# A change to a kernel

A Trainium2 kernel in Tile. Each change is traced through the code before it is run; then its result is given, and at the end why.

## The inputs

From the reference program:

~~~python
D_MODEL = 1024
BATCH = 1
SEQ = 1024
DEPTH = 1
GRID_W = 64
CTX_LEN = 256
HEAD_DIM = 64
ATTN_HEADS = 8
ATTN_KV_HEADS = 2
GQA_GROUP = ATTN_HEADS // ATTN_KV_HEADS
RET_HEADS = 8
ATTN_WIDTH = ATTN_HEADS * HEAD_DIM
KV_WIDTH = ATTN_KV_HEADS * HEAD_DIM
RET_WIDTH = RET_HEADS * HEAD_DIM
MIX_WIDTH = ATTN_WIDTH + RET_WIDTH
IN_PROJ_WIDTH = ATTN_WIDTH + 2 * KV_WIDTH + 4 * RET_WIDTH
SPLITS = (ATTN_WIDTH, ATTN_WIDTH + KV_WIDTH, ATTN_WIDTH + 2 * KV_WIDTH,
          ATTN_WIDTH + 2 * KV_WIDTH + RET_WIDTH, ATTN_WIDTH + 2 * KV_WIDTH + 2 * RET_WIDTH,
          ATTN_WIDTH + 2 * KV_WIDTH + 3 * RET_WIDTH)
FFN_HIDDEN = -(-8 * D_MODEL // (3 * 256)) * 256
N_MOD = 6
QBLOCK = 128
RET_CHUNK = 128
ROPE_BASE = 10000.0
ATTN_SCALE = HEAD_DIM ** -0.5
EPS = 1e-6
kernel_name = 'hybrid_gqa_retention_dit_block'
_drawn_inputs = setup_inputs
def setup_inputs(seed: int = 0) -> dict:
    key = jax.random.key(seed)
    ks = jax.random.split(key, 18)
    D = D_MODEL
    nrm = lambda k, shape: jax.random.normal(k, shape, jnp.float32)
    w = lambda k, shape, fan_in, g=1.0: nrm(k, shape) * (g * fan_in ** -0.5)
    gain = lambda k, shape: 1.0 + 0.05 * nrm(k, shape)
    gammas = 1.0 - 2.0 ** (-5.0 - jnp.arange(RET_HEADS, dtype=jnp.float32))
    base = jnp.log(-jnp.log(gammas))
    return {
        'x': nrm(ks[0], (BATCH, SEQ, D)),
        'c': nrm(ks[1], (BATCH, D)),
        'ctx': nrm(ks[2], (BATCH, CTX_LEN, D)),
        'c_ctx': nrm(ks[3], (D,)),
        'w_mod': w(ks[4], (DEPTH, D, N_MOD * D), D, 0.5),
        'b_mod': 0.02 * nrm(ks[5], (DEPTH, N_MOD * D)),
        'g_pre_mix': gain(ks[6], (DEPTH, D)),
        'g_post_mix': gain(ks[7], (DEPTH, D)),
        'g_pre_ffn': gain(ks[8], (DEPTH, D)),
        'g_post_ffn': gain(ks[9], (DEPTH, D)),
        'w_in': w(ks[10], (DEPTH, D, IN_PROJ_WIDTH), D),
        'q_norm_g': gain(ks[11], (DEPTH, HEAD_DIM)),
        'k_norm_g': gain(ks[12], (DEPTH, HEAD_DIM)),
        'ret_decay_fwd': base + 0.1 * nrm(ks[13], (DEPTH, RET_HEADS)),
        'ret_decay_bwd': base + 0.1 * nrm(ks[14], (DEPTH, RET_HEADS)),
        'w_out': w(ks[15], (DEPTH, MIX_WIDTH, D), MIX_WIDTH),
        'w_ffn_in': w(ks[16], (DEPTH, D, 2 * FFN_HIDDEN), D),
        'w_ffn_out': w(ks[17], (DEPTH, FFN_HIDDEN, D), FFN_HIDDEN),
    }
def setup_inputs(seed=0):
    import zlib
    import numpy as np
    out = dict(_drawn_inputs(seed))
    spreads = {}
    factors = {'g_post_mix': 3.746,
     'g_pre_ffn': 2.991,
     'g_post_ffn': 3.8,
     'q_norm_g': 8.0,
     'k_norm_g': 8.0}
    for name, (base, spread) in spreads.items():
        noise = np.random.default_rng([zlib.crc32(name.encode()), seed]).standard_normal(out[name].shape)
        drawn = base * np.exp(spread * noise) if base else spread * noise
        out[name] = __import__('jax').numpy.asarray(drawn.astype(out[name].dtype))
    for name, factor in factors.items():
        out[name] = (out[name] * factor).astype(out[name].dtype)
    return out
~~~

## The kernel

This version passes the check below. Parts that the changes do not touch are left out, as marked.

~~~python
import math
from contextlib import ExitStack
from itertools import chain, islice
import numpy as np
import concourse.bass as bass
import concourse.tile as tile
from concourse import mybir
from concourse._compat import with_exitstack
F32 = mybir.dt.float32
F32R = mybir.dt.float32r
AF = mybir.ActivationFunctionType
ALU = mybir.AluOpType
AX = mybir.AxisListType
PSUM = bass.MemoryType.PSUM
DRAM = bass.MemoryType.DRAM
P = 128
D = 1024
KT = D // P
N_LAT = 1024
N_CTX = 256
LT = N_LAT // P
CT = N_CTX // P
AT = LT + CT
HD = 64
HA = 8
KV = 2
HR = 8
NIN = 2816
# ... lines 29 to 38 stand in the diff
    cst[i, C_ID + i] = 1.0
    cst[i, C_SW + (i + HD) % P] = 1.0
    cst[:, C_POS + 0] = i + 1
    cst[:, C_POS + 1] = P - i
    cst[:, C_POS + 2] = P - 1 - i
    cst[:, C_POS + 3] = i
    cst[:, C_POS + 4:C_POS + 6] = 1.0
    cst[i[:4], C_S2 + i[:4] % 2] = 1.0
    return cst
# ... lines 48 to 55 stand in the diff
    col = np.broadcast_to(np.arange(GRID_W)[None, :], (rows, GRID_W)).reshape(-1).astype(np.float32)
    nf = HD // 4
    inv = np.power(np.float32(10000.0), (-np.arange(nf, dtype=np.float32) / np.float32(nf))).astype(np.float32)
    ang = np.concatenate([row[:, None] * inv, col[:, None] * inv], axis=-1).astype(np.float32)
    c, s = np.cos(ang), np.sin(ang)
    tab = np.concatenate([c, c, -s, s], axis=-1).astype(np.float32)
    return np.ascontiguousarray(tab.reshape(LT, P, 2 * HD).transpose(1, 0, 2))
def weave(*streams):
    live = [[g, n, 0] for g, n in streams]
    while live:
        s = min(live, key=lambda z: z[2] / z[1])
        try:
            next(s[0])
            s[2] += 1
        except StopIteration:
            live.remove(s)
class Later:
    def __init__(self):
        self.now, self.todo = 0, []
    def after(self, steps, fn, *args):
        self.todo.append((self.now + steps, fn, args))
    def step(self, n=1):
# ... lines 78 to 80 left out
        for _, fn, args in due:
            fn(*args)
@with_exitstack
def hybrid_block(ctx: ExitStack, tc, x, c, cx, c_ctx, w_mod, b_mod, g_pre_mix, g_post_mix,
# ... lines 85 to 87 left out
    V, S, G, T = nc.vector, nc.scalar, nc.gpsimd, nc.tensor
    def f(ap):
        return ap.bitcast(F32)
    def h3(ap):
        return ap.rearrange("p (h d) -> p h d", d=HD)
    def row(ap, n):
        return ap.rearrange("(o h) -> o h", o=1).broadcast_to([P, n])
    def split(hi, lo, src, hi_eng):
        if hi_eng is S:
            S.copy(out=hi, in_=src)
        else:
            hi_eng.tensor_copy(out=hi, in_=src)
        V.tensor_tensor(out=lo, in0=src, in1=f(hi), op=ALU.subtract)
    def mm3(acc, ah, al, bh, bl, first, last):
        T.matmul(acc, lhsT=ah, rhs=bh, start=first, stop=False)
        T.matmul(acc, lhsT=ah, rhs=bl, start=False, stop=False)
        T.matmul(acc, lhsT=al, rhs=bh, start=False, stop=last)
    dram = ctx.enter_context(tc.tile_pool(name="dram", bufs=1, space=DRAM))
    d_p = dram.tile([N_LAT + N_CTX, NIN], F32, name="d_p")
    d_r = dram.tile([N_LAT, 512], F32, name="d_r")
    d_x = dram.tile([N_LAT, D], F32, name="d_x")
    const = ctx.enter_context(tc.tile_pool(name="const", bufs=1))
    small = ctx.enter_context(tc.tile_pool(name="small", bufs=2))
    ident = const.tile([P, P], F32, name="ident")
    mhalf = const.tile([P, HA], F32, name="mhalf")
    V.memset(mhalf, -0.5)
    ab = const.tile([P, 2, KT], F32, name="ab")
    gate = [const.tile([P, D], F32, name=f"gate{i}") for i in range(2)]
    gp = ctx.enter_context(tc.tile_pool(name="gp", bufs=4))
    mT = {}
    kvs = ExitStack()
# ... lines 119 to 127 stand in the diff
    nc.scalar.dma_start(out=cst, in_=cst_d)
    V.tensor_copy(out=ident, in_=cst[:, C_ID:C_ID + P])
    sel = bc.tile([P, 2, P], F32R, name="sel")
    V.tensor_copy(out=sel, in_=cst[:, :2 * P].rearrange("p (a b) -> p a b", b=P))
    identr, SW = sel[:, 0, :], sel[:, 1, :]
    pos = cst[:, C_POS:C_POS + 6]
    ones2 = cst[:, C_POS + 4:C_POS + 6]
    onesf = bc.tile([P, P], F32, name="onesf")
    V.memset(onesf, 1.0)
    ps = ctx.enter_context(tc.tile_pool(name="ps", bufs=4, space=PSUM))
    ps1 = ExitStack()
    pp = ps1.enter_context(tc.tile_pool(name="pp1", bufs=4, space=PSUM))
    def sbank(dt=F32):
        return ps.tile([P, 512], dt, tag="s", name="sb")
    def rsqrt_mean(dst, ssq, n, w):
        V.tensor_scalar(out=ssq, in0=ssq, scalar1=1.0 / n, scalar2=EPS, op0=ALU.mult, op1=ALU.add)
        G.tensor_tensor(out=dst, in0=ssq, in1=mhalf[:, 0:w], op=ALU.pow)
    ph1 = ExitStack()
    hp = ph1.enter_context(tc.tile_pool(name="hp", bufs=1, side="right"))
    hT = [hp.tile([P, 2, KT, P], F32R, name=f"hT{t}") for t in range(AT)]
# ... lines 148 to 153 left out
    for r0, n, src in ((64, 8, c), (72, 8, c_ctx), (0, 48, b_mod), (48, 8, g_pre_mix), (56, 8, g_pre_ffn)):
        nc.sync.dma_start(out=vec_r[r0:r0 + n, :], in_=src.rearrange("(r p) -> r p", p=P))
    bk = sbank()
    T.transpose(out=bk[:, 0:80], in_=vec_r, identity=ident[:80, :80])
    vec = bc.tile([P, 80], F32, name="vec")
    V.tensor_copy(out=vec, in_=bk[:, 0:80])
    bmod = vec[:, 0:48]
    sc = bc.tile([P, KT, 2], F32, name="sc")
    sc4 = bc.tile([P, KT, 4], F32R, name="sc4")
    S.activation(out=sc, in_=vec[:, 64:80].rearrange("p (w k) -> p k w", w=2), func=AF.Silu)
    split(sc4[:, :, 0:2], sc4[:, :, 2:4], sc, V)
    wm_r = w_mod.rearrange("(k p) n -> p k n", p=P)
    a0 = bc.tile([P, KT, 2], F32, name="a0")
    b0 = bc.tile([P, KT, 2], F32, name="b0")
    def modulation(blk):
        mb = sbank()
        for k in range(0, KT, 2):
            wt = xp.tile([P, 2, 512], F32, tag="x", name="wm")
            nc.sync.dma_start(out=wt, in_=wm_r[:, k:k + 2, blk * 512:(blk + 1) * 512])
            for i in range(2):
                h = wp.tile([P, 512], F32R, tag="whi", name="wmh")
                l = wp.tile([P, 512], F32R, tag="wlo", name="wml")
                split(h, l, wt[:, i, :], S)
                T.matmul(mb[0:4, :], lhsT=sc4[:, k + i, :], rhs=h, start=(k + i == 0), stop=False)
                T.matmul(mb[0:4, :], lhsT=sc4[:, k + i, :], rhs=l, start=False, stop=(k + i == KT - 1))
        mr = hw.tile([4, 512], F32, tag="ht", name="mr")
        S.copy(out=mr, in_=mb[0:4, :])
        mt = sbank()
        for i in range(4):
            T.matmul(mt[:, 2 * i:2 * i + 2], lhsT=mr[:, i * P:(i + 1) * P], rhs=cst[0:4, C_S2:C_S2 + 2], start=True, stop=True)
        k0 = (blk % 2) * 4
        dst = (b0 if blk < 2 else a0)[:, k0:k0 + 4, :]
        V.tensor_tensor(out=dst, in0=mt[:, 0:8].rearrange("p (k w) -> p k w", w=2),
                        in1=bmod[:, blk * 4:blk * 4 + 4].unsqueeze(2).broadcast_to([P, 4, 2]), op=ALU.add)
        if blk >= 2:
            V.tensor_scalar(out=dst, in0=dst, scalar1=1.0, scalar2=None, op0=ALU.add)
            V.tensor_tensor(out=dst, in0=dst, in1=vec[:, 48 + k0:52 + k0].unsqueeze(2).broadcast_to([P, 4, 2]), op=ALU.mult)
# ... lines 191 to 194 left out
    def prep_norm(xn):
        jk = hw.tile([P, KT, P], F32, tag="ht", name="jk")
        ss = small.tile([P, 2], F32, tag="ss0", name="ss0")
        S.activation(out=jk.rearrange("p k n -> p (k n)"), in_=xn, func=AF.Square, accum_out=ss[:, 0:1])
        rsqrt_mean(ss[:, 1:2], ss[:, 0:1], D, 1)
        V.tensor_scalar(out=xn, in0=xn, scalar1=ss[:, 1:2], scalar2=None, op0=ALU.mult)
    def prep(t, xn):
        ht = hw.tile([P, KT, P], F32, tag="ht", name="ht")
        wi = 0 if t < LT else 1
        for b in range(2):
            tb = sbank()
            for i in range(4):
                k = b * 4 + i
                T.transpose(out=tb[:, i * P:(i + 1) * P], in_=xn[:, k * P:(k + 1) * P], identity=ident)
            for i in range(4):
                k = b * 4 + i
                S.activation(out=ht[:, k, :], in_=tb[:, i * P:(i + 1) * P], func=AF.Identity,
                             scale=a0[:, k, wi:wi + 1], bias=b0[:, k, wi:wi + 1])
        split(hT[t][:, 0], hT[t][:, 1], ht, V)
    rawp = None
    def load_group(c0, n):
        hi, lo = [], []
        for kt in range(KT):
            if rawp is not None:
                raw = rawp.tile([P, 512], F32, tag="raw", name="raw")
                nc.sync.dma_start(out=raw[:, :n], in_=w_in[kt * P:(kt + 1) * P, c0:c0 + n])
            elif kt % 2 == 0:
                two = xp.tile([P, 2, 512], F32, tag="x", name="raw2")
                nc.sync.dma_start(out=two, in_=w_in.rearrange("(k p) n -> p k n", p=P)[:, kt:kt + 2, c0:c0 + n])
# ... lines 224 to 228 left out
            split(h[:, :n], l[:, :n], raw[:, :n], S)
            hi.append(h)
            lo.append(l)
        return hi, lo
    def proj(t, w, s0, n):
        pb = pp.tile([P, 512], F32, tag="pb", name="pb")[:, 0:n]
        for kt in range(KT):
            mm3(pb, hT[t][:, 0, kt, :], hT[t][:, 1, kt, :], w[0][kt][:, s0:s0 + n], w[1][kt][:, s0:s0 + n],
                kt == 0, kt == KT - 1)
        return pb
    def rope_to(pool, dst, src, t, nh):
        t1 = pool.tile([P, 512], F32, tag="r1", name="r1", bufs=1)[:, :nh * HD].rearrange("p (h d) -> p h d", d=HD)
        t2 = pool.tile([P, 512], F32, tag="r2", name="r2", bufs=1)[:, :nh * HD].rearrange("p (h d) -> p h d", d=HD)
        cb = rope[:, t, 0:HD].unsqueeze(1).broadcast_to([P, nh, HD])
        V.tensor_tensor(out=t1, in0=src, in1=cb, op=ALU.mult)
        for hf in range(2):
            sb = rope[:, t, HD + hf * 32:HD + (hf + 1) * 32].unsqueeze(1).broadcast_to([P, nh, 32])
            V.tensor_tensor(out=t2[:, :, hf * 32:(hf + 1) * 32], in0=src[:, :, (1 - hf) * 32:(2 - hf) * 32], in1=sb, op=ALU.mult)
        G.tensor_tensor(out=dst, in0=t1, in1=t2, op=ALU.add)
    def head_rstd(src, nh):
        sq = wk1.tile([P, 512], F32, tag="sq", name="sq", bufs=2)[:, :nh * HD].rearrange("p (h d) -> p h d", d=HD)
        S.activation(out=sq, in_=src, func=AF.Square)
        ss = small.tile([P, HA], F32, tag="ss", name="ss")
        rs = small.tile([P, HA], F32, tag="rs", name="rs")
        V.tensor_reduce(out=ss[:, :nh], in_=sq, axis=AX.X, op=ALU.add)
        rsqrt_mean(rs[:, :nh], ss[:, :nh], HD, nh)
        return sq, rs
    def head_norm(dst, src, sr, gi, nh):
        sq, rs = sr
        V.tensor_tensor(out=sq, in0=src, in1=rs[:, :nh].unsqueeze(2).broadcast_to([P, nh, HD]), op=ALU.mult)
        G.tensor_tensor(out=dst, in0=sq, in1=gq[:, gi, :].unsqueeze(1).broadcast_to([P, nh, HD]), op=ALU.mult)
# ... lines 260 to 262 left out
        return stp.tile([P, 512], F32, tag="st", name="st", bufs=2)
    def group_a(t, w):
        pb = proj(t, w, 0, 512)
        st = stage()
        if t < LT:
            rope_to(stp, h3(st[:, 0:256]), h3(pb[:, 0:256]), t, 4)
            S.copy(out=st[:, 256:512], in_=pb[:, 256:512])
        else:
            S.copy(out=st, in_=pb)
        spill(t, st, 1536, 512)
    def group_b(t, w):
        st = stage()
        if t < LT:
            pb = proj(t, w, 0, 512)
            rope_to(stp, h3(st), h3(pb), t, 8)
            spill(t, st, 1024, 512)
        else:
            pb = proj(t, w, 256, 256)
            S.copy(out=st[:, 0:256], in_=pb)
            spill(t, st, 1280, 256)
    def group_c(t, w):
        pb = proj(t, w, 0, 512 if t < LT else 256)
        kb, vb = h3(pb[:, 0:128]), h3(pb[:, 128:256])
        if t < LT:
            st = stage()
# ... lines 288 to 300 stand in the diff
            kr_ = wk1.tile([P, KV, HD], F32, tag="kr", name="kr")
            rope_to(stp, kr_, kn, t, KV)
            kn = kr_
        ks = wk1.tile([P, KV, 3 * HD + 1], F32R, tag="ks", name="ks", bufs=2)
        S.copy(out=ks[:, :, 0:HD], in_=kn)
        S.copy(out=ks[:, :, HD:2 * HD], in_=kn)
        V.tensor_tensor(out=ks[:, :, 2 * HD:3 * HD], in0=kn, in1=f(ks[:, :, 0:HD]), op=ALU.subtract)
        V.tensor_copy(out=ks[:, :, 3 * HD:3 * HD + 1], in_=ones2.unsqueeze(2))
        late.after(1, keys, ks, kt_i)
    def keys(ks, kt_i):
        tb = sbank(F32R)
        for kv in range(KV):
            T.transpose(out=tb[:, kv * P:(kv + 1) * P], in_=ks[:, kv, 0:P], identity=identr)
            T.transpose(out=tb[:HD + 1, (2 + kv) * P:(3 + kv) * P], in_=ks[:, kv, P:P + HD + 1], identity=identr)
        tv = f(tb).rearrange("p (a k n) -> p a k n", a=2, n=P)
        S.copy(out=K1[:, :, kt_i * P:(kt_i + 1) * P], in_=tv[:, 0])
        V.tensor_copy(out=K2[:, :, kt_i * P:(kt_i + 1) * P], in_=tv[:HD + 1, 1])
    def group_d(t, w):
        pb = proj(t, w, 0, 512)
        late.after(1, queries, t, pb, head_rstd(h3(pb), HA))
    def queries(t, pb, sr):
        qn = sr[0]
        head_norm(qn, h3(pb), sr, 0, HA)
        st = stage()
        rope_to(stp, h3(st), qn, t, HA)
        spill(t, st, 0, 512)
    def group_e(t, w):
        n = 512 if t < LT else 256
        pb = proj(t, w, 0, n)
        st = stage()
        S.copy(out=st[:, 0:256], in_=pb[:, 0:256])
# ... lines 332 to 336 left out
        st = stage()
        S.activation(out=st[:, 0:256], in_=pb, func=AF.Silu)
        spill(t, st, 2560, 256)
    late = Later()
    def late_mods():
        for c0, kind in ((2048, 2), (3072, 0), (4096, 1), (5120, 3)):
            for blk in range(2):
                cc = c0 + blk * 512
                acc = wk1.tile([P, 512], F32, tag="macc", name="macc", bufs=2)
                for k in range(KT):
                    wt = wk1.tile([P, 512], F32, tag="wm2", name="wm2", bufs=3)
                    nc.sync.dma_start(out=wt, in_=wm_r[:, k, cc:cc + 512])
                    if k == 0:
                        V.tensor_scalar(out=acc, in0=wt, scalar1=sc[:, 0, 0:1], scalar2=None, op0=ALU.mult)
                    else:
                        V.scalar_tensor_tensor(out=acc, in0=wt, scalar=sc[:, k, 0:1], in1=acc, op0=ALU.mult, op1=ALU.add)
                    if k % 2:
                        yield
                late.after(1, late_mod_end, cc, kind, blk, acc)
    def late_mod_end(cc, kind, blk, acc):
        mb = sbank()
        if kind >= 2:
            nsl = slice(blk * 512, (blk + 1) * 512)
            gs = gate[kind - 2][:, nsl]
            nc.sync.dma_start(out=gs, in_=row(b_mod[cc:cc + 512], 512))
            gv = stage()
            nc.sync.dma_start(out=gv, in_=row((g_post_mix, g_post_ffn)[kind - 2][nsl], 512))
            T.matmul(mb, lhsT=onesf, rhs=acc, start=True, stop=True)
            V.tensor_tensor(out=gs, in0=mb, in1=gs, op=ALU.add)
            V.tensor_tensor(out=gs, in0=gs, in1=gv, op=ALU.mult)
        else:
            for i in range(4):
                T.matmul(mb[:, 2 * i:2 * i + 2], lhsT=acc[:, i * P:(i + 1) * P], rhs=ones2, start=True, stop=True)
            k0 = blk * 4
            dst = ab[:, 1 - kind, k0:k0 + 4]
            V.tensor_tensor(out=dst, in0=mb[:, 0:8].rearrange("p (k w) -> p k w", w=2)[:, :, 0],
                            in1=bmod[:, 24 + kind * 8 + k0:28 + kind * 8 + k0], op=ALU.add)
            if kind == 1:
                V.tensor_scalar(out=dst, in0=dst, scalar1=1.0, scalar2=None, op0=ALU.add)
                V.tensor_tensor(out=dst, in0=dst, in1=vec[:, 56 + k0:60 + k0], op=ALU.mult)
    def groups(todo):
        w = w_next = load_group(*todo[0][1:3])
        for g, (fn, c0, n, tiles) in enumerate(todo):
            for i, t in enumerate(tiles):
# ... lines 381 to 383 left out
                late.step()
# ... lines 385 to 388 left out
    decs = bc.tile([P, 2 * HR], F32, name="decs")
    nc.scalar.dma_start(out=decs[:, 0:HR], in_=row(dec_f, HR))
    nc.scalar.dma_start(out=decs[:, HR:2 * HR], in_=row(dec_b, HR))
    gq = bc.tile([P, 2, HD], F32, name="gq")
    nc.scalar.dma_start(out=gq[:, 0, :], in_=row(q_norm_g, HD))
    nc.scalar.dma_start(out=gq[:, 1, :], in_=row(k_norm_g, HD))
    rope = bc.tile([P, LT, 2 * HD], F32, name="rope")
    nc.scalar.dma_start(out=rope, in_=rope_d)
    V.tensor_scalar(out=gq[:, 0, :], in0=gq[:, 0, :], scalar1=float(HD ** -0.5), scalar2=None, op0=ALU.mult)
# ... lines 398 to 401 left out
    for t in range(-2, AT):
        if 2 <= t + 2 < AT:
            xs_.append(prep_load(t + 2))
            prep_norm(xs_[t + 2])
        if 0 <= t + 1 < AT:
            prep(t + 1, xs_[t + 1])
        if t >= 0:
            group_a(t, w)
    ph0.close()
    lg = bc.tile([P, 2 * HR], F32, name="lg")
    S.activation(out=lg, in_=decs, func=AF.Exp)
    V.tensor_scalar(out=lg, in0=lg, scalar1=-1.0, scalar2=None, op0=ALU.mult)
    dk = bc.tile([P, 2, 2 * HR], F32, name="dk")
    for w_ in range(2):
        for d in range(2):
            V.tensor_scalar(out=dk[:, w_].rearrange("p (h d) -> p h d", d=2)[:, :, d], in0=lg[:, d * HR:(d + 1) * HR],
# ... lines 418 to 427 stand in the diff
    ctx_first = list(range(LT, AT)) + list(range(LT))
    project = groups([(group_b, 1024, 512, range(AT)), (group_c, 512, 512, ctx_first), (group_d, 0, 512, range(LT)),
                      (group_e, 2048, 512, ctx_first), (group_f, 2560, 256, range(LT))])
    weave((islice(project, 28), 28), (late_mods(), 34))
    late.step(2)
# ... lines 433 to 445 stand in the diff
        S.copy(out=q3[:, :, HD:2 * HD], in_=qs)
        V.tensor_tensor(out=q3[:, :, 0:HD], in0=qs, in1=f(q3[:, :, HD:2 * HD]), op=ALU.subtract)
        yield
        yield
        t1 = falloc(h, [P, N_LAT], F32R, "t1", 4)
        t2 = falloc(h, [HD + 1, N_LAT], F32R, "t2", 4)
        fr[h] = (t1, t2)
        for b in range(2):
            tb = sbank(F32R)
            for i in range(4):
                T.transpose(out=tb[:, i * P:(i + 1) * P], in_=q3[:, b * 4 + i, 0:P], identity=identr)
            S.copy(out=t1[:, b * 512:(b + 1) * 512], in_=f(tb))
            yield
        mx = small.tile([P, LT, 4], F32, tag="mx", name="mx")
        nm = small.tile([P, LT], F32, tag="nm", name="nm")
        for t in range(LT):
            for j, (k0, n) in enumerate(((0, 512), (512, 512), (1024, 256))):
                sb = sbank()
                T.matmul(sb[:, :n], lhsT=t1[:, t * P:(t + 1) * P], rhs=K1[:, kv, k0:k0 + n], start=True, stop=True)
                V.tensor_reduce(out=mx[:, t, j:j + 1], in_=sb[:, :n], axis=AX.X, op=ALU.max)
            yield
        V.tensor_reduce(out=nm, in_=mx[:, :, 0:3], axis=AX.X, op=ALU.max, negate=True)
        V.tensor_copy(out=q3[:, :, 2 * HD:2 * HD + 1], in_=nm.unsqueeze(2))
        yield
        for b in range(2):
            tb = sbank(F32R)
            for i in range(4):
# ... lines 473 to 480 stand in the diff
    pq = ps2.enter_context(tc.tile_pool(name="pp2", bufs=2, space=PSUM))
    def bank(tag):
        return pq.tile([P, 512], F32, tag=tag, name=tag)
    ats = ExitStack()
    at = ats.enter_context(tc.tile_pool(name="at", bufs=2))
    atf = ats.enter_context(tc.tile_pool(name="atf", bufs=2))
    rts = ExitStack()
    rt = rts.enter_context(tc.tile_pool(name="rt", bufs=1, side="right"))
    def score(h, hf, kt, acc, prev):
        kv, ksl, qsl = h // 4, slice(kt * P, (kt + 1) * P), slice(hf * 512, (hf + 1) * 512)
        t1, t2 = fr[h]
# ... lines 492 to 536 stand in the diff
        for i in range(4):
            T.matmul(rb[:, i * P:(i + 1) * P], lhsT=st["r"][:, 2 * i:2 * i + 2, :].rearrange("p a d -> p (a d)"), rhs=ident,
                     start=True, stop=True)
        if hf == 0:
            mT[r] = gp.tile([P, N_LAT], F32, tag="g", name="mT")
        V.tensor_tensor(out=mT[r][:, hf * 512:(hf + 1) * 512], in0=rb, in1=st["h"], op=ALU.mult)
    def attention():
# ... lines 544 to 563 stand in the diff
        csl = lambda c0: slice(c0 + r * P, c0 + (r + 1) * P)
        qn = rt.tile([P, LT, P], F32, tag="rq", name="rq")
        kn = rt.tile([P, AT, P], F32, tag="rk", name="rk")
        vn = rt.tile([P, AT, P], F32, tag="rv", name="rv")
        gn = rt.tile([P, LT, P], F32, tag="rg", name="rg")
        for tl, c0, n in ((kn, 1280, AT), (vn, 1792, AT), (qn, 768, LT), (gn, 2304, LT)):
# ... lines 570 to 580 stand in the diff
            G.tensor_tensor(out=tf[:, 0, :], in0=tf[:, 0, :], in1=dcs[:, C_MF:C_MF + P], op=ALU.mult)
            G.tensor_tensor(out=tf[:, 1, :], in0=tf[:, 1, :], in1=dcs[:, C_MB:C_MB + P], op=ALU.mult)
# ... lines 583 to 603 stand in the diff
                S.copy(out=U[HD:P, LT + 1 - t], in_=h3(ub[HD:P, 0:P]))
            yield
        if r == 0:
# ... lines 607 to 618 stand in the diff
            for j in range(2):
                V.scalar_tensor_tensor(out=ss[:, i, j, :], in0=ss[:, i - 1, j, :] if i else U[:, 0, j, :],
                                       scalar=cd[:, 2 * r + j:2 * r + j + 1], in1=U[:, i + 1, j, :], op0=ALU.mult, op1=ALU.add)
            if i % 2:
                yield
        St = rt.tile([P, LT, 2, HD], F32, tag="St", name="St")
        S.copy(out=St[0:HD], in_=ss[0:HD])
        for t in range(LT):
# ... lines 627 to 667 stand in the diff
        mu = rt.tile([P, nst], F32, tag="mu", name="mu")
        vr = rt.tile([P, nst], F32, tag="vr", name="vr")
        rs = rt.tile([P, nst], F32, tag="rsg", name="rsg")
        V.tensor_reduce(out=mu, in_=o4, axis=AX.X, op=ALU.add)
        V.tensor_scalar(out=mu, in0=mu, scalar1=1.0 / HD, scalar2=None, op0=ALU.mult)
        V.tensor_tensor(out=o4, in0=o4, in1=mu.unsqueeze(2).broadcast_to([P, nst, HD]), op=ALU.subtract)
        yield
        sq = rt.tile([P, nst, HD], F32, tag="kT", name="gsq")
        S.activation(out=sq, in_=o4, func=AF.Square)
        V.tensor_reduce(out=vr, in_=sq, axis=AX.X, op=ALU.add)
        V.tensor_scalar(out=vr, in0=vr, scalar1=1.0 / HD, scalar2=EPS, op0=ALU.mult, op1=ALU.add)
        for k in range(2):
            G.tensor_tensor(out=rs[:, k * 8:(k + 1) * 8], in0=vr[:, k * 8:(k + 1) * 8], in1=mhalf, op=ALU.pow)
        yield
        V.tensor_tensor(out=o4, in0=o4, in1=rs.unsqueeze(2).broadcast_to([P, nst, HD]), op=ALU.mult)
        G.tensor_tensor(out=gn, in0=o.rearrange("p t j e -> p t (j e)"), in1=gn, op=ALU.mult)
        nc.sync.dma_start(out=d_r[:, r * P:(r + 1) * P].rearrange("(t p) n -> p t n", p=P), in_=gn)
        yield
# ... lines 686 to 692 stand in the diff
    for _ in retained:
        pass
    rts.close()
    wos = ExitStack()
    wop = wos.enter_context(tc.tile_pool(name="wop", bufs=1, side="right"))
    wrp = ExitStack()
    wr = wrp.enter_context(tc.tile_pool(name="wr", bufs=2, side="right"))
    wo = []
    def load_w_out():
        for kt in range(KT):
            h = wop.tile([P, D], F32R, name=f"woh{kt}")
            l = wop.tile([P, D], F32R, name=f"wol{kt}")
            for n in range(2):
                nsl = slice(n * 512, (n + 1) * 512)
                raw = wr.tile([P, 512], F32, tag="raw", name="raw")
                nc.sync.dma_start(out=raw, in_=w_out[kt * P:(kt + 1) * P, nsl])
                split(h[:, nsl], l[:, nsl], raw, V)
                yield
            wo.append((h, l))
    weave((islice(attend, N_AT), N_AT), (load_w_out(), 17))
    wrp.close()
    for _ in attend:
# ... lines 715 to 720 left out
    def pbank(w=1):
        return p3.tile([P, 512], F32, tag="pb", name="pb3") if w else sbank()
    ffs = ExitStack()
    hf_p = ffs.enter_context(tc.tile_pool(name="hfp", bufs=1))
    hfT = [hf_p.tile([P, 2, N_LAT], F32R, name=f"hfT{k}") for k in range(KT)]
# ... lines 726 to 729 left out
    wk3 = ph3.enter_context(tc.tile_pool(name="wk3", bufs=2))
    rTs, mixed = {}, {}
    def mix_in(t):
        tsl = slice(t * P, (t + 1) * P)
        rn = wk3.tile([P, 512], F32, tag="rn", name="rn", bufs=1)
        nc.sync.dma_start(out=rn, in_=d_r[tsl, :])
        tb = sbank()
        for i in range(4):
            T.transpose(out=tb[:, i * P:(i + 1) * P], in_=rn[:, i * P:(i + 1) * P], identity=ident)
        rT = rTs[t] = wk3.tile([P, 2, KT, P], F32R, tag="rT", name="rT")
        for k in range(4):
            split(rT[:, 0, k], rT[:, 1, k], mT[k][:, tsl], V)
        split(rT[:, 0, 4:8], rT[:, 1, 4:8], tb.rearrange("p (k n) -> p k n", n=P), S)
    def mix_out(t):
        rT = rTs.pop(t)
        pbs = mixed[t] = [pbank(1), pbank(1)]
        for n in range(2):
            nsl = slice(n * 512, (n + 1) * 512)
            for kt in range(KT):
                mm3(pbs[n], rT[:, 0, kt, :], rT[:, 1, kt, :], wo[kt][0][:, nsl], wo[kt][1][:, nsl], kt == 0, kt == KT - 1)
    def after_mix(t):
        pbs = mixed.pop(t)
        tsl = slice(t * P, (t + 1) * P)
        xt = wk3.tile([P, D], F32, tag="xt", name="xt", bufs=2)
        nc.sync.dma_start(out=xt, in_=x[tsl, :])
# ... lines 755 to 759 left out
        V.tensor_tensor(out=ss[:, 0:1], in0=sq2[:, 0:1], in1=sq2[:, 1:2], op=ALU.add)
        rsqrt_mean(ss[:, 1:2], ss[:, 0:1], D, 1)
        for n in range(2):
            nsl = slice(n * 512, (n + 1) * 512)
            V.scalar_tensor_tensor(out=mx[:, nsl], in0=pbs[n], scalar=ss[:, 1:2], in1=gate[0][:, nsl], op0=ALU.mult, op1=ALU.mult)
        V.tensor_tensor(out=xt, in0=xt, in1=mx, op=ALU.add)
        nc.sync.dma_start(out=d_x[tsl, :], in_=xt)
        s4 = small.tile([P, 2], F32, tag="s4", name="s4")
        S.activation(out=mx, in_=xt, func=AF.Square, accum_out=s4[:, 0:1])
        rsqrt_mean(s4[:, 1:2], s4[:, 0:1], D, 1)
        V.tensor_scalar(out=mx, in0=xt, scalar1=s4[:, 1:2], scalar2=None, op0=ALU.mult)
        for b in range(2):
            tb = sbank()
            for i in range(4):
                kt = b * 4 + i
                T.transpose(out=tb[:, i * P:(i + 1) * P], in_=mx[:, kt * P:(kt + 1) * P], identity=ident)
            for i in range(4):
                kt = b * 4 + i
                ht = wk3.tile([P, P], F32, tag="ht", name="ht", bufs=4)
                S.activation(out=ht, in_=tb[:, i * P:(i + 1) * P], func=AF.Identity,
                             scale=ab[:, 0, kt:kt + 1], bias=ab[:, 1, kt:kt + 1])
                split(hfT[kt][:, 0, tsl], hfT[kt][:, 1, tsl], ht, V)
    w1_v = w_ffn_in.rearrange("(k p) n -> p k n", p=P)
    def load_w1(pool, j):
        ws = []
        for g in range(2):
# ... lines 786 to 789 left out
            split(hl[:, 0], hl[:, 1], raw, S)
            ws.append(hl)
        return ws
    def ffn_in(ws, j, hf):
        sl_ = slice(hf * 512, (hf + 1) * 512)
        pbs = []
        for g in range(2):
            pb = pbank()
            for kt in range(KT):
                mm3(pb, ws[g][:, 0, kt, :], ws[g][:, 1, kt, :], hfT[kt][:, 0, sl_], hfT[kt][:, 1, sl_], kt == 0, kt == KT - 1)
            pbs.append(pb)
        S.activation(out=act[j][:, sl_], in_=pbs[0], func=AF.Silu)
        V.tensor_tensor(out=act[j][:, sl_], in0=pbs[1], in1=act[j][:, sl_], op=ALU.mult)
# ... lines 803 to 821 left out
    act = [acp.tile([P, N_LAT], F32, name=f"act{j}") for j in range(HT)]
    S.copy(out=act[0][:, 0:512], in_=early)
    ws = w1_0
    for j in range(HT):
        if j + 1 < HT:
            w_next = load_w1(w1p if j % 2 else w1q, j + 1)
        for hf in range(2):
            if j or hf:
                ffn_in(ws, j, hf)
# ... lines 831 to 836 left out
    yp = ph5.enter_context(tc.tile_pool(name="yp", bufs=1))
    y0 = yp.tile([P, LT, 512], F32, name="y0")
    sqy = yp.tile([P, LT, 2], F32, name="sqy")
    def ffn_out_in(n, t0, t1, j):
        nsl, w = slice(n * 512, (n + 1) * 512), (t1 - t0) * P
        if (n, j) == (0, 0):
            raw = gp.tile([P, 512], F32, tag="g", name="raw0")
            hl = gp.tile([P, 2, 512], F32R, tag="g", name="w20")
            a2 = [gp.tile([P, N_LAT], F32R, tag="g", name="a20") for _ in range(2)]
        else:
            raw = w2p.tile([P, 512], F32, tag="raw", name="raw")
            hl = w2p.tile([P, 2, 512], F32R, tag="hl", name="w2")
            a2 = [w2p.tile([P, N_LAT], F32R, tag=tg, name=tg) for tg in ("ah", "al")]
        nc.sync.dma_start(out=raw, in_=w_ffn_out[j * P:(j + 1) * P, nsl])
        split(hl[:, 0], hl[:, 1], raw, S)
        split(a2[0][:, 0:w], a2[1][:, 0:w], act[j][:, t0 * P:t1 * P], V)
        return hl, a2
    def ffn_out(blocks):
        ready = [ffn_out_in(*blocks[0][0:3], 0)]
        for b, (n, t0, t1, end) in enumerate(blocks):
            pbs = [pbank(t % 2) for t in range(t0, t1)]
            for j in range(HT):
                hl, a2 = ready.pop(0)
                if j + 1 < HT:
                    ready.append(ffn_out_in(n, t0, t1, j + 1))
# ... lines 862 to 874 left out
        S.activation(out=jk, in_=y0[:, t, :], func=AF.Square, accum_out=sqy[:, t, 0:1])
        G.tensor_tensor(out=y0[:, t, :], in0=y0[:, t, :], in1=gate[1][:, 0:512], op=ALU.mult)
    def second_half(t, pb):
        tsl = slice(t * P, (t + 1) * P)
        xt = yp.tile([P, D], F32, tag="xt", name="xt", bufs=3)
        nc.sync.dma_start(out=xt, in_=d_x[tsl, :])
        jk = yp.tile([P, 512], F32, tag="jk", name="jk", bufs=2)
        S.activation(out=jk, in_=pb, func=AF.Square, accum_out=sqy[:, t, 1:2])
        yg = yp.tile([P, 512], F32, tag="yg", name="yg", bufs=2)
        V.tensor_tensor(out=yg, in0=pb, in1=gate[1][:, 512:D], op=ALU.mult)
        ss = small.tile([P, 2], F32, tag="ss5", name="ss5")
        V.tensor_tensor(out=ss[:, 0:1], in0=sqy[:, t, 0:1], in1=sqy[:, t, 1:2], op=ALU.add)
        rsqrt_mean(ss[:, 1:2], ss[:, 0:1], D, 1)
        ot = yp.tile([P, D], F32, tag="ot", name="ot", bufs=2)
        V.scalar_tensor_tensor(out=ot[:, 0:512], in0=y0[:, t, :], scalar=ss[:, 1:2], in1=xt[:, 0:512], op0=ALU.mult, op1=ALU.add)
        V.scalar_tensor_tensor(out=ot[:, 512:D], in0=yg, scalar=ss[:, 1:2], in1=xt[:, 512:D], op0=ALU.mult, op1=ALU.add)
# ... lines 891 to 901 left out
def kernel(**inputs):
# ... lines 903 to 910 left out
    for name, a in host.items():
        arrays[f"in_{name}"] = a
        args.append(nc.dram_tensor(f"in_{name}", a.shape, mybir.dt.from_np(a.dtype), kind="ExternalInput").ap())
    args.append(nc.dram_tensor("out_0", (N_LAT, D), F32, kind="ExternalOutput").ap())
# ... lines 915 to 918 left out
~~~

## The check

Each version is built for the chip and then run in the instruction-level simulator with its race detector on. The run must end, and the outputs must be finite and agree with the reference within bounds. A version can fail by a data race, a semaphore race, a deadlock, NaN or inf, wrong values, a read of memory that it has not written, or a refusal by the build. The simulator fills memory that was never written with NaN and refuses most reads of bytes that still belong to an earlier tile. Tile gives a tile its slot at its first write; tiles of one tag take their slots in the order in which the code first writes them, while other ready work may be reordered; a deadlock over slots is found when the kernel is built.

## Change 1, to the kernel above

~~~diff
--- before.py
+++ after.py
@@ -29,10 +29,9 @@
 HID = 2816
 HT = HID // P
 EPS = 1e-6
-WHOLE = (4, 8)
 GRID_W = 64
 C_ID, C_SW, C_POS, C_S2, C_N = 0, 128, 256, 262, 264
-C_DF, C_DB, C_MF, C_MB = 0, 128, 256, 384
+C_DF, C_DB, C_MF, C_MB, C_PR = 0, 128, 256, 384, 512
 def shape_constants():
     cst = np.zeros((P, C_N), np.float32)
     i = np.arange(P)
@@ -48,8 +47,9 @@
 def decay_constants():
     i = np.arange(P)
     diff = (i[None, :] - i[:, None]).astype(np.float32)
+    rows = np.where(i[:, None] < HD, i[None, :] + 1, P - i[None, :])
     return np.concatenate([np.maximum(diff, 0), np.maximum(-diff, 0), (diff >= 0) * np.float32(HD ** -0.5),
-                           (diff <= 0) * np.float32(HD ** -0.5)], axis=1).astype(np.float32)
+                           (diff <= 0) * np.float32(HD ** -0.5), rows], axis=1).astype(np.float32)
 def rope_constants():
     rows = N_LAT // GRID_W
     row = np.broadcast_to(np.arange(rows)[:, None], (rows, GRID_W)).reshape(-1).astype(np.float32)
@@ -119,9 +119,7 @@
     kvp = kvs.enter_context(tc.tile_pool(name="kvp", bufs=1))
     K1 = kvp.tile([P, KV, AT * P], F32R, name="K1")
     K2 = kvp.tile([HD + 1, KV, AT * P], F32R, name="K2")
-    VV = [kvp.tile([P, KV, 3 * HD], F32 if k in WHOLE else F32R, name=f"VV{k}") for k in range(AT)]
-    for k in WHOLE:
-        V.memset(VV[k], 0.0)
+    VV = [kvp.tile([P, KV, HD], F32, name=f"VV{k}") for k in range(AT)]
     bcs = ExitStack()
     bc = bcs.enter_context(tc.tile_pool(name="bc", bufs=1, side="right"))
     cst = bc.tile([P, C_N], F32, name="cst")
@@ -288,13 +286,7 @@
             rope_to(stp, h3(st[:, 0:256]), h3(pb[:, 256:512]), t, 4)
             spill(t, st, 768, 256)
         kt_i = t + CT if t < LT else t - LT
-        vt = VV[kt_i]
-        if kt_i in WHOLE:
-            S.copy(out=vt[:, :, HD:2 * HD], in_=vb)
-        else:
-            S.copy(out=vt[:, :, 0:HD], in_=vb)
-            S.copy(out=vt[:, :, 2 * HD:3 * HD], in_=vb)
-            V.tensor_tensor(out=vt[:, :, HD:2 * HD], in0=vb, in1=f(vt[:, :, 0:HD]), op=ALU.subtract)
+        S.copy(out=VV[kt_i], in_=vb)
         kn = wk1.tile([P, KV, HD], F32, tag="kn", name="kn")
         head_norm(kn, kb, head_rstd(kb, KV), 1, KV)
         if t < LT:
@@ -418,10 +410,11 @@
                             scalar1=pos[:, 2 * w_ + d:2 * w_ + d + 1], scalar2=None, op0=ALU.mult)
     S.activation(out=dk, in_=dk, func=AF.Exp)
     V.tensor_scalar(out=dk[:, 1, :], in0=dk[:, 1, :], scalar1=float(HD ** -0.5), scalar2=None, op0=ALU.mult)
+    lgd = bc.tile([P, HR], F32, name="lgd")
     cd = bc.tile([P, HR], F32, name="cd")
     for d in range(2):
-        S.activation(out=cd[d * HD:(d + 1) * HD, :], in_=lg[d * HD:(d + 1) * HD, d * HR:(d + 1) * HR],
-                     func=AF.Exp, scale=float(P))
+        V.tensor_copy(out=lgd[d * HD:(d + 1) * HD, :], in_=lg[d * HD:(d + 1) * HD, d * HR:(d + 1) * HR])
+    S.activation(out=cd, in_=lgd, func=AF.Exp, scale=float(P))
     rawp = ph1.enter_context(tc.tile_pool(name="rawp", bufs=4))
     wks = ExitStack()
     wk1 = wks.enter_context(tc.tile_pool(name="wk1", bufs=1))
@@ -433,13 +426,15 @@
     wks.close()
     qs2, fr = {}, {}
     def falloc(first, shape, dt, tag, bufs):
+        if first == 1:
+            return kvp.tile(shape, dt, name=f"{tag}b")
         if first == 0:
             return gp.tile(shape, dt, tag="g", name=tag)
         return atf.tile(shape, dt, tag=tag, name=tag, bufs=bufs)
     def front(h):
         kv = h // 4
         if h % 2 == 0:
-            qs2[h // 2] = falloc(h // 2, [P, LT, P], F32, "qs", 1)
+            qs2[h // 2] = falloc(h, [P, LT, P], F32, "qs", 1)
             nc.sync.dma_start(out=qs2[h // 2], in_=d_p[0:N_LAT, h * HD:(h + 2) * HD].rearrange("(t p) n -> p t n", p=P))
         q3 = falloc(h, [P, LT, 2 * HD + 2], F32R, "q3", 2)
         qs = qs2[h // 2][:, :, (h % 2) * HD:(h % 2 + 1) * HD]
@@ -473,8 +468,9 @@
                 T.transpose(out=tb[:HD + 1, i * P:(i + 1) * P], in_=q3[:, b * 4 + i, HD:2 * HD + 1], identity=identr)
             S.copy(out=t2[:, b * 512:(b + 1) * 512], in_=f(tb[:HD + 1]))
             yield
-    N_FR, N_RT, N_AT = 15, 39, 40
-    weave((project, 18), (front(0), N_FR))
+    N_FR = 15
+    SKEW, V_ADDS = 2, (4, 8)
+    weave((project, 18), (chain(front(0), front(1)), 2 * N_FR))
     ph1.close()
     ps1.close()
     ps2 = ExitStack()
@@ -492,45 +488,31 @@
         sb = sbank()
         T.matmul(sb, lhsT=K1[:, kv, ksl], rhs=t1[:, qsl], start=True, stop=False)
         T.matmul(sb, lhsT=K2[:, kv, ksl], rhs=t2[:, qsl], start=False, stop=True)
-        p = at.tile([P, 512], F32, tag="p", name="p", bufs=5)
+        p = at.tile([P, 512], F32, tag="p", name="p", bufs=8)
         S.activation(out=p, in_=sb, func=AF.Exp)
-        if kt in WHOLE:
-            ph = pl = None
-        else:
-            ph = at.tile([P, 512], F32R, tag="ph", name="ph", bufs=4)
-            pl = at.tile([P, 512], F32R, tag="pl", name="pl", bufs=4)
-            split(ph, pl, p, V if h >= 6 and kt % 2 else S)
         if kt:
-            eng = V if kt == 8 or (h >= 6 and kt == 4) else G
+            eng = V if kt in V_ADDS else G
             eng.tensor_tensor(out=acc, in0=prev if kt == 1 else acc, in1=p, op=ALU.add)
-        return p, ph, pl
-    def weigh(h, kt, p, ph, pl, st):
+        return p
+    def weigh(r, kt, ps_, st):
         if kt == 0:
             st["o"] = bank("o")
-        w0 = HD if h % 2 else 0
-        if kt in WHOLE:
-            T.matmul(st["o"], lhsT=VV[kt][:, h // 4, HD - w0:HD - w0 + P], rhs=p, start=False, stop=False)
-        else:
-            vt = VV[kt][:, h // 4, w0:w0 + P]
-            T.matmul(st["o"], lhsT=vt, rhs=ph, start=(kt == 0), stop=False)
-            T.matmul(st["o"], lhsT=vt, rhs=pl, start=False, stop=(kt == AT - 1))
+        for j in range(2):
+            T.matmul(st["o"][j * HD:(j + 1) * HD, :], lhsT=VV[kt][:, r // 2, :], rhs=ps_[j], start=(kt == 0), stop=(kt == AT - 1))
         if kt == AT - 1:
-            own, other = slice(w0, w0 + HD), slice(HD - w0, P - w0)
-            S.copy(out=st["x"][other, :], in_=st["o"][other, :])
-            S.copy(out=st["h"][own, :], in_=st["o"][own, :])
+            S.copy(out=st["h"], in_=st["o"])
     def sums(st):
         zb = sbank()
         for i in range(4):
             for j, a in enumerate(st["a"]):
                 cc = (i * 2 + j) * 2
-                T.matmul(zb[:, cc:cc + 2], lhsT=a[:, i * P:(i + 1) * P], rhs=ones2, start=True, stop=True)
+                for w in range(2):
+                    T.matmul(zb[w * HD:(w + 1) * HD, cc:cc + 2], lhsT=a[:, i * P + w * HD:i * P + (w + 1) * HD], rhs=ones2,
+                             start=True, stop=True)
         rz = at.tile([P, 16], F32, tag="rz", name="rz", bufs=1)
         V.reciprocal(out=rz, in_=zb[:, 0:16])
         rw = at.tile([P, 8, HD], F32, tag="rw", name="rw", bufs=1)
         S.copy(out=rw, in_=rz.rearrange("p (a b) -> p a b", b=2)[:, :, 0:1].broadcast_to([P, 8, HD]))
-        xb = sbank()
-        T.matmul(xb, lhsT=SW, rhs=st["x"], start=True, stop=True)
-        V.tensor_tensor(out=st["h"], in0=xb, in1=st["h"], op=ALU.add)
         st["r"] = rw
     def normalise(r, hf, st):
         rb = sbank()
@@ -544,20 +526,20 @@
         late = Later()
         for r in range(4):
             for hf in range(2):
-                st = {"a": [], "x": at.tile([P, 512], F32R, tag="xt", name="xt", bufs=1),
+                st = {"a": [at.tile([P, 512], F32, tag="acc", name="acc", bufs=4) for _ in range(2)],
                       "h": at.tile([P, 512], F32, tag="oh", name="oh")}
-                for j in range(2):
-                    st["a"].append(at.tile([P, 512], F32, tag="acc", name="acc", bufs=3))
-                    p = None
-                    for kt in range(AT):
-                        p, ph, pl = score(2 * r + j, hf, kt, st["a"][j], p)
-                        late.after(2, weigh, 2 * r + j, kt, p, ph, pl, st)
-                        if j and kt == AT - 1:
-                            late.after(5, sums, st)
-                            late.after(8, normalise, r, hf, st)
+                last = [None, None]
+                for kt in range(AT):
+                    for j in range(2):
+                        last[j] = score(2 * r + j, hf, kt, st["a"][j], last[j])
+                        if j:
+                            late.after(SKEW, weigh, r, kt, list(last), st)
+                            if kt == AT - 1:
+                                late.after(SKEW + 3, sums, st)
+                                late.after(SKEW + 6, normalise, r, hf, st)
                         late.step()
                         yield
-        for _ in range(9):
+        for _ in range(SKEW + 8):
             late.step()
             yield
     def ret_load(r):
@@ -570,11 +552,13 @@
             nc.sync.dma_start(out=tl, in_=d_p[0:n * P, csl(c0)].rearrange("(t p) n -> p t n", p=P))
         return qn, kn, vn, gn
     rin = {}
-    dcs = rt.tile([P, 4 * P], F32, name="dcs")
+    dcs = rt.tile([P, 5 * P], F32, name="dcs")
     nc.sync.dma_start(out=dcs, in_=dec_d)
     DT = rt.tile([P, HR, P], F32, name="DT")
+    QD = rt.tile([P, HR, P], F32, name="QD")
     def decay_matrices():
         for h in range(HR):
+            S.activation(out=QD[:, h, :], in_=dcs[:, C_PR:C_PR + P], func=AF.Exp, scale=lgd[:, h:h + 1])
             tf = rt.tile([P, 2, P], F32, tag="im", name="dtt", bufs=2)
             S.activation(out=tf[:, 0, :], in_=dcs[:, C_DF:C_DF + P], func=AF.Exp, scale=lg[:, h:h + 1])
             S.activation(out=tf[:, 1, :], in_=dcs[:, C_DB:C_DB + P], func=AF.Exp, scale=lg[:, HR + h:HR + h + 1])
@@ -583,21 +567,22 @@
             G.tensor_tensor(out=DT[:, h, :], in0=tf[:, 0, :], in1=tf[:, 1, :], op=ALU.add)
     def retain(r):
         qn, kn, vn, gn = ret_load(r)
-        def decayed(src, t, w):
+        def decayed(t):
             y = rt.tile([P, 2, 2, HD], F32, tag="qk2", name="qk2", bufs=3)
-            G.tensor_tensor(out=y, in0=h3(src[:, t, :]).unsqueeze(2).broadcast_to([P, 2, 2, HD]),
-                            in1=dk[:, w, 4 * r:4 * r + 4].rearrange("p (j d) -> p j d", d=2).unsqueeze(3).broadcast_to([P, 2, 2, HD]),
+            G.tensor_tensor(out=y, in0=h3(kn[:, t, :]).unsqueeze(2).broadcast_to([P, 2, 2, HD]),
+                            in1=dk[:, 1, 4 * r:4 * r + 4].rearrange("p (j d) -> p j d", d=2).unsqueeze(3).broadcast_to([P, 2, 2, HD]),
                             op=ALU.mult)
             return y
         U = rt.tile([P, LT + 1, 2, HD], F32, tag="U", name="U")
-        k2 = [decayed(kn, 0, 1)]
+        k2 = [decayed(0)]
         for t in range(AT):
             if t + 1 < AT:
-                k2.append(decayed(kn, t + 1, 1))
+                k2.append(decayed(t + 1))
             ub = bank("r")
             for j in range(2):
-                T.matmul(ub[:, j * HD:(j + 1) * HD], lhsT=k2[t][:, j].rearrange("p a d -> p (a d)"),
-                         rhs=vn[:, t, j * HD:(j + 1) * HD], start=True, stop=True)
+                for d in range(2):
+                    T.matmul(ub[d * HD:(d + 1) * HD, j * HD:(j + 1) * HD], lhsT=k2[t][:, j, d, :],
+                             rhs=vn[:, t, j * HD:(j + 1) * HD], start=True, stop=True)
             if t != LT - 1:
                 S.copy(out=U[0:HD, t + 2 if t < LT else t - LT], in_=h3(ub[0:HD, 0:P]))
             if t:
@@ -607,12 +592,21 @@
             decay_matrices()
         qT = rt.tile([P, N_LAT], F32, tag="qT", name="qT")
         kT = rt.tile([P, N_LAT], F32, tag="kT", name="kT")
-        for nat, tr in ((qn, qT), (kn, kT)):
+        q2T = rt.tile([P, 2, N_LAT], F32, tag="q2T", name="q2T")
+        for nat, tr in ((kn, kT), (qn, qT)):
             for b in range(2):
                 tb = bank("r")
+                bsl = slice(b * 512, (b + 1) * 512)
                 for i in range(4):
                     T.transpose(out=tb[:, i * P:(i + 1) * P], in_=nat[:, b * 4 + i, :], identity=ident)
-                S.copy(out=tr[:, b * 512:(b + 1) * 512], in_=tb)
+                S.copy(out=tr[:, bsl], in_=tb)
+                if nat is qn:
+                    for j in range(2):
+                        for d in range(2):
+                            dsl = slice(d * HD, (d + 1) * HD)
+                            V.tensor_tensor(out=q2T[dsl, j, bsl].rearrange("p (t n) -> p t n", n=P),
+                                            in0=tb[j * HD:(j + 1) * HD].rearrange("p (t n) -> p t n", n=P),
+                                            in1=QD[dsl, 2 * r + j, :].unsqueeze(1).broadcast_to([HD, 4, P]), op=ALU.mult)
                 yield
         ss = rt.tile([P, LT, 2, HD], F32, tag="ro", name="ss")
         for i in range(LT):
@@ -627,41 +621,37 @@
             S.copy(out=St[HD:P, t], in_=ss[HD:P, LT - 1 - t])
         yield
         o = rt.tile([P, LT, 2, HD], F32, tag="ro", name="ro")
-        def inner(t, q2):
+        def inner(t):
             tsl = slice(t * P, (t + 1) * P)
             ibs = [bank("r") for _ in range(2)]
             for j in range(2):
                 hsl = slice(j * HD, (j + 1) * HD)
                 T.matmul(ibs[j][:, 0:P], lhsT=kT[hsl, tsl], rhs=qT[hsl, tsl], start=True, stop=True)
-            q2b = sbank()
-            for j in range(2):
-                T.transpose(out=q2b[:, j * P:(j + 1) * P], in_=q2[:, j].rearrange("p a d -> p (a d)"), identity=ident)
-            q2T = rt.tile([P, 2, P], F32, tag="q2T", name="q2T", bufs=2)
-            S.copy(out=q2T, in_=q2b[:, 0:2 * P].rearrange("p (a n) -> p a n", n=P))
             im = rt.tile([P, 2, P], F32, tag="im", name="im", bufs=2)
             for j in range(2):
                 V.tensor_tensor(out=im[:, j, :], in0=ibs[j][:, 0:P], in1=DT[:, 2 * r + j, :], op=ALU.mult)
-            return q2T, im
-        def outer(t, q2T, im):
+            return im
+        def outer(t, im):
             ob = sbank()
             for j in range(2):
                 esl = slice(j * HD, (j + 1) * HD)
-                T.matmul(ob[:, esl], lhsT=im[:, j, :], rhs=vn[:, t, esl], start=True, stop=False)
-                T.matmul(ob[:, esl], lhsT=q2T[:, j, :], rhs=St[:, t, j, :], start=False, stop=True)
+                for w in range(2):
+                    wsl = slice(w * HD, (w + 1) * HD)
+                    T.matmul(ob[wsl, esl], lhsT=im[:, j, wsl], rhs=vn[:, t, esl], start=True, stop=False)
+                for w in range(2):
+                    T.matmul(ob[w * HD:(w + 1) * HD, esl], lhsT=q2T[:, j, t * P + w * HD:t * P + (w + 1) * HD], rhs=St[:, t, j, :],
+                             start=False, stop=True)
             S.copy(out=o[:, t], in_=h3(ob[:, 0:P]))
-        q2 = [decayed(qn, 0, 0)]
         prev = None
         for t in range(LT):
-            if t + 1 < LT:
-                q2.append(decayed(qn, t + 1, 0))
-            cur = inner(t, q2[t])
+            cur = inner(t)
             yield
             if t:
-                outer(t - 1, *prev)
+                outer(t - 1, prev)
                 yield
             prev = cur
         yield
-        outer(LT - 1, *prev)
+        outer(LT - 1, prev)
         yield
         o4 = o.rearrange("p t j e -> p (t j) e")
         nst = LT * 2
@@ -686,7 +676,7 @@
     N_FR, N_RT, N_AT = 13, 38, 42
     attend = attention()
     retained = chain(*(retain(r) for r in range(4)))
-    for n, fronts in ((9, [1]), (N_AT - 9, [2, 3]), (N_AT, [4, 5]), (N_AT, [6, 7])):
+    for n, fronts in ((N_AT, [2, 3]), (N_AT, [4, 5]), (N_AT, [6, 7])):
         n_r = n * 4 * N_RT // (3 * N_AT) + 1
         weave((islice(attend, n), n), (chain(*(front(h) for h in fronts)), len(fronts) * N_FR + 1),
               (islice(retained, n_r), n_r))
~~~

### Trace

1. Diff in order.
 - Constants: `WHOLE` goes. `dec_d` gains 128 columns at `C_PR` (512), so it is 640 wide.
 - `VV`: ten F32 tiles [128, 2, 64], written by one `S.copy(out=VV[kt_i], in_=vb)`.
 - `lgd` [128, 8] is new in `bc`, and `cd` is computed from it.
 - `falloc`: head 1 goes to `kvp`, head 0 to `gp`, others to `atf`. `qs` is passed `h`.
 - First weave: `chain(front(0), front(1))` with weight 30.
 - `score`/`weigh`/`sums`: plain F32, with `p` bufs 8, `acc` bufs 4, and `ph`, `pl`, `xt` gone. Outputs go to PSUM halves 0-63 and 64-127.
 - `attention`: the loop becomes kt outside, j inside.
 - Retention: `QD`, `q2T` [128, 2, 1024], split matmuls, `decayed` on keys only.
 - Last weaves: the step with n = 9 and fronts [1] is removed. The first is now (42, [2, 3]).

2. `VV` sizes. Each tile goes from 2·192·4 = 1536 B to 512 B, so ten give back 10240 B. Head 1 adds `q3b` 8·130·4 = 4160 B, `t1b` 4096 B and `t2b` 4096 B, 12352 B in all. Net growth in `kvp` is 2112 B; the total on the left side cannot be formed from the printed lines.

3. `lgd` and `cd`. For d = 0 the copy fills partitions 0-63 from columns 0-7; for d = 1 partitions 64-127 from columns 8-15. All 128 partitions are written before `S.activation(out=cd, in_=lgd, ...)`. The value is exp(128·lg) as before.

4. `falloc`. `front(0)` takes `qs`, `q3`, `t1`, `t2`: four tiles of tag "g", with bufs 4. `front(1)` has h % 2 = 1, so it allocates no `qs` and reads `qs2[0]`. `front(2)` now passes 2, so its `qs` lands in `atf`. `mT[0]` reuses the slot of `qs` or that of `q3`; the last reader of `qs` is in `front(1)`, traced before attention begins. `mT[1]` takes the other of these two slots, also finished by then. No circular wait there.

5. `weigh`. Does one half's `start=True` clear the other's bits? Output 0-63 covers quadrants 0 and 1, output 64-127 quadrants 2 and 3. The Trainium skill (PSUM) says that the clear covers the bank times the quadrants written, so the halves are independent. At kt = 0 each half starts, and at kt = 9 each stops. Operands `VV` and `p` are both F32, K = 128, M = 64, N = 512 (one bank). `list(last)` copies the pair, so a later overwrite of `last` does no harm.

6. `p` slots. `weigh` for kt is queued at the j = 1 step with SKEW 2, so it fires two `late.step()` calls after registration counting that same step's call, or about one kt later. Live `p` tiles number four or so, below 8. `acc` takes two per half; `sums` comes five steps after the last score, against 4 bufs. Both fit.

7. `sums`. The column pairs cc = 0..14 get both halves, w = 0 and 1, from `a[:, i*P + w*64 ...]`. Every group starts and stops in one matmul, so bit clearing loses nothing, and `zb[:, 0:16]` is fully written before the reciprocal.

8. Retention `ub`: d = 0 writes partitions 0-63, d = 1 64-127, each matmul complete in itself. In `outer` for j = 0 both halves start, then both accumulate; j = 1 starts after j = 0 is complete. A clear at j = 1 takes bits only and the sums of j = 0 stay. `q2T`: row d·64 + c holds q of head j times `QD`, where rows below 64 use i+1 and the rest P-i. These are the factors of `pos` columns 0 and 1. The multiply has one PSUM input and one SBUF input, legal on VectorE. `QD` is written in `decay_matrices` at r = 0, before the transposes.

9. The loop order in `attention` against the weaves. Count `front` yields: two after `q3`, two for `t1`, eight for maxima, one for `nm`, two for `t2`: 15. Advance 14 writes `t2[:, 0:512]` and advance 15 writes `t2[:, 512:1024]`. `attention` yields once per (kt, j): 20 per half, 40 per r. Advance 40 ends r = 0. Advance 41 is `score(2, 0, 0, ...)`, and advance 42 is now `score(3, 0, 0, ...)`. Under the old nesting advance 42 was head 2, kt 1, and head 3 came at advance 51.

10. Is `front(3)` complete by advance 42? The context line keeps `N_FR, N_RT, N_AT = 13, 38, 42`. The first weave has n = 42 for `attend`, weight 2·13 + 1 = 27 for the fronts, which really need 30 advances. `weave` picks the smallest count/weight. Before `attend` makes advance 42 its ratio is 41/42 = 0.976. The fronts at 26 have 0.963 and go first; at 27 they have 1.0 and `attend` goes. So exactly 27 front advances precede it: 15 of `front(2)` and 12 of `front(3)`. Advance 12 of a head is the last maximum, t = 7. The `retained` stream changes neither ratio.

11. What `score(3, 0, 0)` reads. `t1, t2 = fr[3]` exists, since `fr[h]` is set at advance 3, so Python raises nothing. `T.matmul(sb, lhsT=K2[:, kv, ksl], rhs=t2[:, qsl], ...)` reads `t2[:, 0:512]`. Its first write is front advance 29, traced two advances later. Dependencies follow trace order, so nothing makes this matmul wait for that write; the write is instead a later access. The tile is a fresh one in tag `t2`, and it has no slot at that point.

12. Head 2 at advance 41: the ratio 40/42 gives the fronts 26 advances, past 15, so it is complete. The second weave repeats the fault: head 5 is met at global advance 82, the 40th of that weave, ratio 39/42, with 26 front advances made, and `t2` of head 5 unwritten. For heads 0 and 1 the earlier weave drains completely, so they are safe.

13. Weighing. The PSUM halves, bit clearing, decay factors and slot counts close. The early read of head 3's `t2` is fixed by the trace order and so holds on every schedule. The forecast is a read of a tile that has not been written, met at the build or at the first simulated access. Should the build object to it in its own way, or NaN surface first, the cause is the same.

Verdict before the run: it reads memory that it has not written, or goes out of bounds (chance of passing: 4 in 100).

### Result

The version read memory that it had not written, or went out of bounds.

~~~text
RuntimeError: Attempt to read data for sbuf tensor t2_4264 (id: 700) accessed memory that's potentially conflicting with
  - ht_1002 (line 200, id: 212)
~~~

## Trying a fix

Steps 10 and 11 found this; step 12 found its repeat at head 5. `t2_4264` (id 700) is then a `t2` tile from `atf`, most likely head 3's. The conflicting `ht_1002` (id 212, line 200) is the allocation in `prep`, whose bytes that slot inherits.

~~~diff
--- before.py
+++ after.py
@@ -674,5 +674,5 @@
         nc.sync.dma_start(out=d_r[:, r * P:(r + 1) * P].rearrange("(t p) n -> p t n", p=P), in_=gn)
         yield
-    N_FR, N_RT, N_AT = 13, 38, 42
+    N_FR, N_RT, N_AT = 13, 38, 40
     attend = attention()
     retained = chain(*(retain(r) for r in range(4)))
~~~

`attention` yields 40 times per r, so each weave now ends at a pair boundary. Since `weave` drains its fronts, heads 3, 5 and 7 are complete before advances 42, 82 and 122. Tile sizes stay, and `n_r` remains 51. Head 6 reuses head 2's slot only after advance 80. The remaining 50 advances are drained later. The risk is a hidden fault in the split matmuls or `q2T`, which the stopped run may not have reached. Chance of passing: 83 in 100.

The patched version passed the check.

The pass confirms that stopping each weave at 40 advances closes the fault; the patched version was not run on a chip. It cures the order: all 30 front advances are made before the next r starts. The whole change stays. Given up are two attention advances in each of the three weaves, and two in the later weave with `load_w_out()`, which also takes `N_AT`; the advances themselves are made later. Setting `N_FR` to 16, weight 33, with `N_AT` left at 42, would also do by count, but was not tried.

## Why change 1 failed

The deciding rule, from the code, the checker's description and the message, is that a read traced before the first write gets no wait for it.

Before the change all of j = 0 came before j = 1, so head 3 was first read at advance 51, after its weave had drained at 42.

A chip would be harmed too, since the code has no earlier write and the matmul would take leftover bytes; not run.

The trace in hindsight. The forecast was right, and by the right cause. Steps 9 to 11 decided it, and their counts of yields and advances hold. Step 12's second case also holds: head 5 would be met with 11 of its own 15 advances made.

The third weave, which step 12 does not count, repeats it. Head 7 is met at that weave's 38th advance, ratio 37/42, with 24 front advances made, 9 of them its own. The patched version has none of the three, because its weaves stop at 40.

Step 2 left the left-side space total open, since lines are missing; the simulator reached a read, so the build accepted the space. The first run stopped at this read and so did not settle the values in steps 5, 7 and 8. The patched version keeps those lines and passed, so its outputs agree with the reference within bounds.

To carry over. When a change reorders a generator that is woven with its producers by fixed counts, recount at which advance each consumer first reads and how many advances the producer has really made by then, and compare that with its true yield count rather than its weight.
